# A change to a kernel

A Trainium2 kernel in Tile. Each change is traced through the code before it is run; then its result is given, and at the end why.

## The inputs

From the reference program:

~~~python
D_MODEL = 1024
BATCH = 1
SEQ = 256
DEPTH = 2
HEAD_DIM = 64
SWA_Q_HEADS = 8
SWA_KV_HEADS = 2
SWA_WINDOW = 128
MOBA_HEADS = 8
MOBA_BLOCK = 256
MOBA_TOPK = 3
MOBA_Q_CHUNK = 32
D_FF = 4 * D_MODEL
ROPE_THETA = 10000.0
NORM_EPS = 1e-6
NEG_INF = -1e30
SWA_Q_W = SWA_Q_HEADS * HEAD_DIM
SWA_KV_W = SWA_KV_HEADS * HEAD_DIM
MOBA_W = MOBA_HEADS * HEAD_DIM
IN_SPLITS = [SWA_Q_W, SWA_KV_W, SWA_KV_W, MOBA_W, MOBA_W, MOBA_W, D_MODEL, D_MODEL]
IN_W = int(sum(IN_SPLITS))
IN_OFFSETS = [int(o) for o in np.cumsum(IN_SPLITS)[:-1]]
_gather_bh = jax.vmap(jax.vmap(_take_blocks))
GRID_W = 64
CTX_LEN = 256
EPS = 1e-6
N_MIXERS = 3
POOL_SLOT, ATTN_SLOT, SGU_SLOT = 0, 1, 2
N_POOL_LAYERS = len(range(POOL_SLOT, DEPTH, N_MIXERS))
N_ATTN_LAYERS = len(range(ATTN_SLOT, DEPTH, N_MIXERS))
N_SGU_LAYERS = len(range(SGU_SLOT, DEPTH, N_MIXERS))
CTX_LAST_READER = max([i for i in range(DEPTH) if i % N_MIXERS == ATTN_SLOT], default=-1)
POOL_WINDOWS = (2, 4, 8, 16)
def setup_inputs(seed=0):
    out = dict(first_inputs(seed))
    for name, value in second_inputs(seed + 1).items():
        if name != "x":
            out[name + "_2"] = value
    return out
def setup_inputs(seed=0):
    import zlib
    import numpy as np
    out = dict(_drawn_inputs(seed))
    spreads = {}
    factors = {'rms_mix': 7.011,
     'q_norm_swa': 8.0,
     'k_norm_swa': 8.0,
     'q_norm_moba': 8.0,
     'k_norm_moba': 8.0,
     'swa_sinks': 8.0,
     'ctx_2': 3.568,
     'norm1_g_2': 8.0,
     'norm2_g_2': 5.165,
     'pool_b_2': 7.707,
     'pool_ls_2': 8.0,
     'attn_qg_2': 8.0,
     'attn_kg_2': 8.0,
     'moe_brg_2': 21.959,
     'moe_bre_2': 8.0}
    for name, (base, spread) in spreads.items():
        noise = np.random.default_rng([zlib.crc32(name.encode()), seed]).standard_normal(out[name].shape)
        drawn = base * np.exp(spread * noise) if base else spread * noise
        out[name] = __import__('jax').numpy.asarray(drawn.astype(out[name].dtype))
    for name, factor in factors.items():
        out[name] = (out[name] * factor).astype(out[name].dtype)
    return out
~~~

## The kernel

This version passes the check below. Parts that the changes do not touch are left out, as marked.

~~~python
from collections import deque
from contextlib import ExitStack
import heapq
import numpy as np
import concourse.bass as bass
import concourse.tile as tile
from concourse import mybir
from concourse._compat import with_exitstack
F32 = mybir.dt.float32
F32R = mybir.dt.float32r
F16 = mybir.dt.float16
BF16 = mybir.dt.bfloat16
I32 = mybir.dt.int32
AF = mybir.ActivationFunctionType
ALU = mybir.AluOpType
AX = mybir.AxisListType
PSUM = bass.MemoryType.PSUM
DRAM = bass.MemoryType.DRAM
P = 128
D = 1024
NK = D // P
EPS = 1e-6
NEG = -1e30
RATES = ((0.7, 0.7), (0.7, 0.7))
CTX_AT = 5
RAW = 5
EXTRA = 1
PAGES = 7
AHEAD = 2
NHL = 4
HP = 200
SLOTS = (96, 128)
TWO_PI = 6.283185307179586
def _consts():
    f = np.float32
    p = np.arange(P)
    c = {}
    ident = np.eye(P, dtype=f)
    causal = np.where(p[None, :] <= p[:, None], 0.0, NEG).astype(f)
    prev = np.where(p[None, :] > p[:, None], 0.0, NEG).astype(f)
    zero = np.zeros((P, P), f)
    inv = (f(10000.0) ** (-np.arange(32, dtype=f) / f(32))).astype(f)
    inv2 = (f(10000.0) ** (-np.arange(0, 32, 2, dtype=f) / f(32))).astype(f)
    t = np.arange(256)
    ang = np.stack([t // 64, t % 64], -1).astype(f)[..., None] * inv2
    cs = np.stack([np.cos(ang), np.sin(ang)], 1).astype(f)
    cs = np.repeat(cs[:, :, :, None, :], 2, axis=3).reshape(2, P, 2, 64).transpose(1, 0, 2, 3)
    less = (p[:, None] < p[None, :]).astype(f)
    tok = (p[:, None] + P * np.arange(4)[None, :]).astype(f)
    iota = np.broadcast_to(np.arange(P, dtype=f), (P, P))
    c["cst"] = np.ascontiguousarray(np.concatenate(
        [ident, np.broadcast_to(inv, (P, 32)), cs.reshape(P, 256), tok, iota], axis=1).astype(f))
    c["cst2"] = np.ascontiguousarray(np.concatenate([causal, prev, causal, causal, zero, causal, less], axis=1).astype(f))
    band = np.zeros((256, 4, 256), np.float64)
    for g, w in enumerate((2, 4, 8, 16)):
        for o in range(256):
            lo, hi = max(o - w // 2, 0), min(o + w // 2, 256)
            band[lo:hi, g, o] = 1.0 / (hi - lo)
            band[o, g, o] -= 1.0
    band = np.stack([band[0:P, :, 0:136], band[P:256, :, 120:256]], 1)
    band = band.reshape(P, 2, 2, 2, 136).transpose(2, 0, 1, 3, 4)
    c["band"] = np.ascontiguousarray(band.reshape(2, P, 544).astype(f))
    return c
class Kern:
    def __init__(s, ctx, tc, A, out, dbg=None):
        s.tc, s.nc, s.A, s.out = tc, tc.nc, A, out
        s.dbg = dbg or {}
        pool = lambda name, bufs=1, **kw: ctx.enter_context(tc.tile_pool(name=name, bufs=bufs, **kw))
        s.cp = pool("cp")
        s.wp = pool("wp")
        s.sp = pool("sp")
        s.ps = pool("ps", space=PSUM)
# ... lines 73 to 78 left out
    def nm(s, base):
        s.n += 1
        return f"{base}_{s.n}"
    def st(s, shape, dt=F32, tag=None, bufs=2):
        return s.sp.tile(shape, dt, name=s.nm(tag), tag=tag, bufs=bufs)
    def phase(s, name):
        s.nest(None)
        if s.ap_ctx:
            s.ap_ctx.__exit__(None, None, None)
        s.ap_ctx = s.tc.tile_pool(name=name, bufs=1) if name else None
        s.ap = s.ap_ctx.__enter__() if name else None
    def mid(s, name):
        if s.mid_ctx:
            s.mid_ctx.__exit__(None, None, None)
        s.mid_ctx = s.tc.tile_pool(name=name, bufs=1) if name else None
        if name:
            s.ctxx = s.mid_ctx.__enter__().tile([P, 2, D], F32, name="ctxx")
    def nest(s, name):
        if s.bp_ctx:
            s.bp_ctx.__exit__(None, None, None)
        s.bp_ctx = s.tc.tile_pool(name=name, bufs=1) if name else None
        s.bp = s.bp_ctx.__enter__() if name else None
    def bt(s, shape, dt=F32, tag=None, bufs=1):
        return s.bp.tile(shape, dt, name=s.nm(tag), tag=tag, bufs=bufs)
    def at(s, shape, dt=F32, tag=None, bufs=1):
        return s.ap.tile(shape, dt, name=s.nm(tag), tag=tag, bufs=bufs)
    def pt(s, tag, bufs):
        return s.ps.tile([P, 512], F32, name=s.nm(tag), tag=tag, bufs=bufs)
    def mm(s):
        return s.pt("mm", 3)
    def acc(s):
        return s.pt("acc", 4)
    def tr(s):
        return s.pt("tr", 1)
    def later(s, fn, delay):
        heapq.heappush(s.fq, (s.tick + delay, len(s.fq) + s.n, fn))
        s.n += 1
    def fill(s):
        s.tick += 1
        while s.fq and s.fq[0][0] <= s.tick:
            heapq.heappop(s.fq)[2]()
    def drain(s):
        while s.fq:
            heapq.heappop(s.fq)[2]()
    def mm3(s, ps, sH, sL, wH, wL, start, stop):
        mm = s.nc.tensor.matmul
        mm(ps, sH, wH, start=start, stop=False)
        mm(ps, sH, wL, start=False, stop=False)
        mm(ps, sL, wH, start=False, stop=stop)
    def rstd(s, ms, n):
        r = s.st([P, n], tag="rstd", bufs=6)
        s.nc.gpsimd.tensor_scalar(r, ms, EPS, 0.0, ALU.add, ALU.add)
        s.nc.gpsimd.tensor_tensor(r, r, s.nhalf[:, 0:1].to_broadcast([P, n]), ALU.pow)
        return r
    def plan(s):
        A = s.A
        L = []
        credit = [0.0]
        def w(key, parts, shape, rate=None):
            L.append(("w", key, parts, shape))
            credit[0] += s.rate if rate is None else rate
            while credit[0] >= 1 and pend:
                ada(*pend.popleft())
                credit[0] -= 1
        def kn(ap):
            return ap.rearrange("(k p) n -> p k n", p=P)
        def ada(m, j, q):
            src = A["w_ada"][m] if m < 2 else A["w_mod_2"][m - 2]
            L.append(("a", (m, j, q), [(None, kn(src[q * 256:(q + 1) * 256, j * D:(j + 1) * D]))], [P, 2, D]))
        S = s.dbg.get("sections", ("b10", "b11", "l0", "l1"))
# ... lines 149 to 158 left out
        def need(m, j):
            while pend and (m, j, 3) in pend:
                ada(*pend.popleft())
        def cols(key, src, c0, w0=512):
            for q in range(2):
                w(key + (q,), [(None, kn(src[q * 512:(q + 1) * 512, c0:c0 + w0]))], [P, 4, 512])
        def halves(key, src):
            for h in range(2):
                w(key + (h,), [(None, kn(src[:, h * 512:(h + 1) * 512]))], [P, 4, 512])
# ... lines 168 to 192 left out
        def moe(l):
            for e in range(16):
                for q in range(2):
                    w(("gu", l, e, q),
                      [(0, kn(A["moe_wg_2"][l, e][q * 512:(q + 1) * 512])),
                       (1, kn(A["moe_wu_2"][l, e][q * 512:(q + 1) * 512]))], [P, 4, 512])
                if e:
                    w(("wd", l, e - 1), [(None, kn(A["moe_wd_2"][l, e - 1]))], [P, 2, 1024])
            w(("wd", l, 15), [(None, kn(A["moe_wd_2"][l, 15]))], [P, 2, 1024])
# ... lines 202 to 214 left out
        s.nd = 0
        s.np_ = 0
        s.half = 0
        s.rawt = {}
        s.ready = deque()
        s.held = 0
        s.give(RAW)
    def page(s, shape, dt=F32):
        return s.wp.tile(shape, dt, name=s.nm("page"), tag="raw", bufs=PAGES)
    def hold(s, n):
        s.held += n
    def give(s, n):
        for _ in range(n):
            if s.held:
                s.held -= 1
            else:
                s.dma()
    def dma(s):
        if s.nd >= len(s.L):
            return
        if s.held:
            s.held -= 1
            return
        kind, key, parts, shape = s.L[s.nd]
        raw = s.page(shape)
        for where, src in parts:
            dst = raw if where is None else raw[:, :, where * 256:(where + 1) * 256]
            s.nc.sync.dma_start(dst, src)
        s.rawt[s.nd] = raw
        s.nd += 1
    def pump(s):
        kind, key, parts, shape = s.L[s.np_]
        if kind == "w":
            raw = s.rawt[s.np_]
            kh = shape[1] // 2
            sh = [P, kh, shape[2]]
            src = raw[:, s.half * kh:(s.half + 1) * kh]
            H = s.wp.tile(sh, F32R, name=s.nm("H"), tag="H", bufs=NHL)
            Lo = s.wp.tile(sh, F32R, name=s.nm("L"), tag="L", bufs=NHL)
            s.nc.scalar.copy(H, src)
            s.nc.vector.tensor_sub(Lo, src, H.bitcast(F32))
            s.ready.append((key + (s.half,), H, Lo))
            s.half ^= 1
            if s.half:
                return
        else:
            s.ada_piece(s.rawt[s.np_], *key)
        s.rawt.pop(s.np_)
        s.np_ += 1
        s.dma()
    def take(s, *key):
        while not s.ready:
            s.pump()
        k, H, Lo = s.ready.popleft()
        assert k == key, (k, key)
        while len(s.ready) < AHEAD and s.np_ < len(s.L):
            s.pump()
        return H, Lo
    def flush_ada(s, m, j):
        while (m, j) not in s.done:
            assert s.np_ < len(s.L) and s.L[s.np_][0] == "a", (m, j, s.L[s.np_][:2])
            s.pump()
    def ada_piece(s, raw, m, j, q):
        nc = s.nc
        vecs = [0] if m < 2 else ([1, 2] if (m == 2 or j < 2) else [1])
        if q == 0:
            s.aacc = {v: s.st([P, D], tag="aacc", bufs=3) for v in vecs}
        for v in vecs:
            a = s.aacc[v]
            for k in range(2):
                c = s.sc[:, 8 * v + 2 * q + k:8 * v + 2 * q + k + 1]
                if q == 0 and k == 0:
                    nc.scalar.activation(a, raw[:, k], AF.Copy, scale=c)
                else:
                    nc.vector.scalar_tensor_tensor(a, raw[:, k], c, a, ALU.mult, ALU.add)
        if q == 3:
            for v in vecs:
                r = s.st([P, 8], tag="ared", bufs=3)
                for h in range(2):
                    t = s.mm() if m == 0 and j < 2 else s.tr()
                    for i in range(4):
                        nc.tensor.transpose(t[:, i * P:(i + 1) * P], s.aacc[v][:, (4 * h + i) * P:(4 * h + i + 1) * P], s.ident)
                    if m == 0 and j < 2:
                        nc.vector.tensor_reduce(r[:, 4 * h:4 * h + 4], t.rearrange("p (a b) -> p a b", a=4), AX.X, ALU.add)
                        continue
                    for i in range(4):
                        o = s.st([P, P], tag="adump", bufs=1)
                        nc.scalar.activation(o, t[:, i * P:(i + 1) * P], AF.Copy, accum_out=r[:, 4 * h + i:4 * h + i + 1])
                b = s.bT[m // 2][:, (m % 2) * 48 + 8 * j:(m % 2) * 48 + 8 * j + 8]
                s.mod[m, v, j] = s.cp.tile([P, 8], F32, name=s.nm("mod"))
                nc.vector.tensor_add(s.mod[m, v, j], r, b)
            s.done.add((m, j))
    def a_col(s, m, v, which, g):
        a = s.st([P, 8], tag="acol", bufs=4)
        s.nc.vector.scalar_tensor_tensor(a, s.mod[m, v, which], 1.0, g, ALU.add, ALU.mult)
        return a
    def row(s, col, bufs=None, dst=None):
        if dst is not None:
            r = dst
        else:
            r = s.at([P, 2, D], tag="th", bufs=2)[:, 0] if bufs is None else s.bt([P, D], tag="row", bufs=bufs)
        for h in range(2):
            t = s.mm()
            for k in range(4):
                s.nc.tensor.transpose(t[:, k * P:(k + 1) * P], col[:, 4 * h + k:4 * h + k + 1].to_broadcast([P, P]), s.ident)
            s.nc.scalar.copy(r[:, h * 512:(h + 1) * 512], t)
        return r
    def row2(s, col, tag):
        r = [s.st([P, 512], tag=tag, bufs=2) for _ in range(2)]
        for h in range(2):
            t = s.mm()
            for k in range(4):
                s.nc.tensor.transpose(t[:, k * P:(k + 1) * P], col[:, 4 * h + k:4 * h + k + 1].to_broadcast([P, P]), s.ident)
            s.nc.scalar.copy(r[h], t)
        return r
    def setup(s):
        nc, A = s.nc, s.A
        q = nc.sync
        r8 = lambda ap: ap.rearrange("a (b c) -> (a b) c", c=P)
        rows = s.st([P, 3, P], tag="q1", bufs=2)
        nc.vector.memset(rows[:, 2], 0.0)
        rowc = s.st([8, P], tag="rowc", bufs=1)
        q.dma_start(rowc, r8(A["c"]))
        cst = s.cp.tile([P, A["cst"].shape[1]], F32, name="cst")
        q.dma_start(cst, A["cst"])
        s.x = s.cp.tile([P, 2, D], F32, name="x")
        s.plan()
        q.dma_start(s.x, s.dbg.get("x", A["x"])[0].rearrange("(t p) d -> p t d", p=P))
        q.dma_start(rows[0:96, 0], r8(A["b_ada"]))
        q.dma_start(rows[96:112, 0], r8(A["rms_mix"]))
        q.dma_start(rows[112:128, 0], r8(A["rms_mlp"]))
        o = 0
        def cut(w):
            nonlocal o
            o += w
            return cst[:, o - w:o]
        s.ident = cut(128)
        s.invf = cut(32)
        s.cs2 = cut(256).rearrange("p (t c d) -> p t c d", t=2, c=2)
        s.tok = cut(4)
        s.iota = cut(128)
        s.sc = s.cp.tile([P, 24], F32, name="sc")
        t = s.tr()
        nc.tensor.transpose(t[:, 0:8], rowc, s.ident[0:8, 0:8])
        nc.scalar.activation(s.sc[:, 0:8], t[:, 0:8], AF.Silu)
        s.nhalf = s.cp.tile([P, 1], F32, name="nhalf")
        nc.vector.memset(s.nhalf, -0.5)
        s.mod = {}
        s.done = set()
        cols = s.cp.tile([P, 3, P], F32, name="cols")
        s.bT = [cols[:, 0, 0:96], cols[:, 1, 0:96]]
        s.g_mix = [cols[:, 0, 96 + 8 * l:104 + 8 * l] for l in range(2)]
        s.g_mlp = [cols[:, 0, 112 + 8 * l:120 + 8 * l] for l in range(2)]
        s.g_n1 = [cols[:, 1, 96 + 8 * l:104 + 8 * l] for l in range(2)]
        s.g_n2 = [cols[:, 1, 112 + 8 * l:120 + 8 * l] for l in range(2)]
        s.pb = cols[:, 2, 24:32]
        s.pls = cols[:, 2, 32:40]
        def vec_cols(i):
            t = s.tr()
            nc.tensor.transpose(t[:, 0:P], rows[:, i], s.ident)
            nc.vector.tensor_copy(cols[:, i], t[:, 0:P])
        vec_cols(0)
        if s.L[0][1][0:2] == (0, 0):
            s.flush_ada(0, 1)
        q.dma_start(rows[8:16, 2], r8(A["c_2"]))
        q.dma_start(rows[16:24, 2], A["c_ctx_2"].rearrange("(b c) -> b c", c=P))
        q.dma_start(rows[24:32, 2], A["pool_b_2"][0].rearrange("a (b c) -> (a b) c", c=P))
        q.dma_start(rows[32:40, 2], r8(A["pool_ls_2"]))
        q.dma_start(rows[0:96, 1], r8(A["b_mod_2"]))
        q.dma_start(rows[96:112, 1], r8(A["norm1_g_2"]))
        q.dma_start(rows[112:128, 1], r8(A["norm2_g_2"]))
        c2 = [s.st([P, 384], tag="q2", bufs=2) for _ in range(2)] + [s.st([P, P], tag="q3", bufs=2)]
        for i in range(3):
            q.dma_start(c2[i], A["cst2"][:, 384 * i:min(384 * i + 384, 896)])
        pos = s.cp.tile([P, 2], I32, name="pos")
        q.dma_start(pos, A["positions"].rearrange("o (t p) -> p (o t)", p=P), allow_slow_non_contiguous=True)
        s.gains = s.cp.tile([P, 4, 2, 64], F32, name="gains")
        for i, n in enumerate(("q_norm_swa", "k_norm_swa", "q_norm_moba", "k_norm_moba")):
            q.dma_start(s.gains[:, i], A[n].partition_broadcast(P))
        s.gain2 = s.cp.tile([P, 2, 64], F32, name="gain2")
        q.dma_start(s.gain2[:, 0:1], A["attn_qg_2"].partition_broadcast(P))
        q.dma_start(s.gain2[:, 1:2], A["attn_kg_2"].partition_broadcast(P))
        s.sink = s.cp.tile([P, 2, 8], F32, name="sink")
        q.dma_start(s.sink, A["swa_sinks"].partition_broadcast(P))
        def rest():
# ... lines 400 to 402 left out
            s.identb = s.cp.tile([P, P], BF16, name="identb")
            nc.vector.tensor_copy(s.identb, s.ident)
            s.maskb = [None, None]
            for i in range(2):
                s.maskb[i] = s.cp.tile([P, 384], BF16, name=f"maskb{i}")
                nc.vector.tensor_copy(s.maskb[i], c2[i])
            s.less16 = s.cp.tile([P, P], F16, name="less16")
            nc.vector.tensor_copy(s.less16, c2[2])
            s.ones16 = s.cp.tile([P, P], F16, name="ones16")
            nc.vector.memset(s.ones16, 1.0)
            s.im8 = s.cp.tile([P, 4], F32, name="im8")
            nc.vector.tensor_scalar(s.im8, s.iota[:, 0:4], -8.0, None, ALU.add)
            s.iotam = s.cp.tile([P, P], F32, name="iotam")
            nc.vector.tensor_scalar(s.iotam, s.iota, -1024.0, None, ALU.add)
            s.nsink = s.cp.tile([P, 2, 8], F32, name="nsink")
            nc.vector.tensor_scalar(s.nsink, s.sink, -1.0, None, ALU.mult)
            posf = s.cp.tile([P, 2], F32, name="posf")
            nc.vector.tensor_copy(posf, pos)
            ang = s.st([P, 512], tag="q4", bufs=2)[:, 0:64].rearrange("p (a b) -> p a b", a=2)
            for t in range(2):
                nc.vector.tensor_scalar(ang[:, t], s.invf, posf[:, t:t + 1], None, ALU.mult)
            s.cossin = s.cp.tile([P, 2, 2, 32], F32, name="cossin")
            C1 = 6.28125
            C2 = float(np.float32(np.float32((TWO_PI - C1) * 2 ** 20).astype(np.int64) / 2 ** 20))
            C3 = TWO_PI - C1 - C2
            M = 12582912.0
            for i, (sh, add) in enumerate(((0.25, TWO_PI / 4), (0.0, 0.0))):
                kk = s.st([P, 512], tag="q3", bufs=2)[:, 0:64].rearrange("p (a b) -> p a b", a=2)
                nc.vector.tensor_scalar(kk, ang, 1.0 / TWO_PI, sh, ALU.mult, ALU.add)
                nc.vector.tensor_scalar(kk, kk, M, None, ALU.add)
                nc.vector.tensor_scalar(kk, kk, M, None, ALU.subtract)
                r = s.st([P, 512], tag="q1", bufs=2)[:, 0:64].rearrange("p (a b) -> p a b", a=2)
# ... lines 435 to 442 left out
    def norm_rows(s, x_t):
        nc = s.nc
        sq = s.st([P, D], tag="xn", bufs=2)
        ss = s.st([P, 1], tag="ss", bufs=4)
        nc.scalar.activation(sq, x_t, AF.Square, scale=1.0 / 32, accum_out=ss)
        r = s.rstd(ss, 1)
        xn = s.st([P, D], tag="xn", bufs=2)
        nc.vector.tensor_scalar(xn, x_t, r, None, ALU.mult)
        return xn
    def norm_T(s, *a):
        with s.tc.high_priority(offset=HP):
            s.norm_T_(*a)
# ... lines 455 to 471 left out
    def hl(s, tag="hT"):
        return s.at([P, 8, 256], F32R, tag=tag + "H"), s.at([P, 8, 256], F32R, tag=tag + "L")
    def hl4(s):
        u = s.page([P, 2, 4, 256], F32R)
        return u[:, 0], u[:, 1]
    def rope_tables(s, l):
        nc = s.nc
        CG = s.bt([P, 4, 2, 64], tag="CG")
        SG = s.bt([P, 4, 2, 64], tag="SG")
        for i in range(4):
            g = s.gains[:, i, l].rearrange("p (h w) -> p h w", h=2)
            for t in range(2):
                for tab, j in ((CG, 0), (SG, 1)):
                    nc.vector.tensor_mul(tab[:, i, t].rearrange("p (h w) -> p h w", h=2), g,
                                         s.cossin[:, t, j][:, None, :].to_broadcast([P, 2, 32]))
        return CG, SG
    def head_rstd(s, src, nh):
        nc = s.nc
        ss = s.st([P, 8], tag="hss", bufs=4)
        for h in range(nh):
            o = s.st([P, P], tag="adump", bufs=1)
            nc.scalar.activation(o[:, 0:64], src[:, h * 64:(h + 1) * 64], AF.Square, scale=0.125, accum_out=ss[:, h:h + 1])
        return s.rstd(ss[:, 0:nh], nh)
    def head_norm(s, src, nh):
        nc = s.nc
        n = nh * 64
        r = s.head_rstd(src, nh)
        qn = s.st([P, 512], tag="q2", bufs=2)
        nc.vector.tensor_mul(qn[:, 0:n].rearrange("p (h d) -> p h d", d=64), src.rearrange("p (h d) -> p h d", d=64),
                             r[:, :, None].to_broadcast([P, nh, 64]))
        return qn
    def head_rope(s, qn, nh, CG, SG, w, dst, psum=False):
        nc = s.nc
        n = nh * 64
        v = lambda t: t[:, 0:n].rearrange("p (h d) -> p h d", d=64)
        qc = s.st([P, 512], tag="q3", bufs=2)
        qs = s.st([P, 512], tag="q1", bufs=2)
        (nc.vector if psum else nc.gpsimd).tensor_mul(v(qc), v(qn), CG[:, None, :].to_broadcast([P, nh, 64]))
        nc.vector.tensor_mul(v(qs), v(qn), SG[:, None, :].to_broadcast([P, nh, 64]))
        hv = lambda t: t[:, 0:n].rearrange("p (a b w) -> p a b w", b=2, w=w)
        c, sn, d = hv(qc), hv(qs), hv(dst)
        nc.vector.tensor_sub(d[:, :, 0], c[:, :, 0], sn[:, :, 1])
        nc.vector.tensor_add(d[:, :, 1], c[:, :, 1], sn[:, :, 0])
    def block1(s, l):
        nc = s.nc
        s.flush_ada(l, 1)
        H, Lo = s.hl()
# ... lines 519 to 526 left out
        CG, SG = s.rope_tables(l)
        qT = s.bt([P, 8, 256], tag="qT")
        kT = s.bt([P, 6, 256], tag="kT")
# ... lines 530 to 532 left out
        o = [s.hl4() for _ in range(2)]
        def to_T(rows, pairs, dst, t):
            ps = s.acc()
            for i, (c0, j) in enumerate(pairs):
                nc.tensor.transpose(ps[:, i * P:(i + 1) * P], rows[:, c0:c0 + P], s.ident)
            j0 = pairs[0][1]
            nc.scalar.copy(dst[:, j0:j0 + len(pairs), t * P:(t + 1) * P],
                           ps[:, 0:len(pairs) * P].rearrange("p (a b) -> p a b", b=P))
        qs = {}
        def qk(ps, t, nh, gi, c0):
            src = ps[:, c0:c0 + nh * 64]
            dst = s.st([P, 512], tag="q4", bufs=2)
# ... lines 545 to 617 left out
        H, Lo = s.hl()
# ... lines 619 to 625 left out
            def post(t):
                r = s.st([P, 512], tag="q1", bufs=2)
                m = s.st([P, 512], tag="q2", bufs=2)
                nc.scalar.activation(m, ps[t], AF.Relu)
                nc.scalar.activation(r, m, AF.Square)
                pt = s.tr()
                for f in range(4):
                    nc.tensor.transpose(pt[:, f * P:(f + 1) * P], r[:, f * P:(f + 1) * P], s.ident)
                v = pt.rearrange("p (a b) -> p a b", b=P)
                d = uH[:, :, t * P:(t + 1) * P]
                nc.scalar.copy(d, v)
                nc.vector.tensor_sub(uL[:, :, t * P:(t + 1) * P], v, d.bitcast(F32))
# ... lines 638 to 662 left out
        def down(i, u):
            uH, uL = u
            for h in range(2):
                s.proj([y[0][h], y[1][h]], uH, uL, ("dn", l, i, h), 2, 2, first=i == 0, last=i == 7)
# ... lines 667 to 678 left out
        for t in range(2):
            for h in range(2):
# ... lines 681 to 684 left out
                s.residual(s.x[:, t, h * 512:(h + 1) * 512], y[t][h], gt[:, h * 512:(h + 1) * 512])
    def proj(s, ps, H, Lo, key, kk, n, post=None, first=True, last=True, k0=0, tmajor=False):
        if not isinstance(H, list):
            H, Lo = [H[:, :, t * P:(t + 1) * P] for t in range(2)], [Lo[:, :, t * P:(t + 1) * P] for t in range(2)]
        nt = len(ps)
        def part(i, t, w):
            for k in range(kk):
                kx = k0 + kk * i + k
                s.mm3(ps[t], H[t][:, kx], Lo[t][:, kx], w[0][:, k], w[1][:, k],
                      first and i == 0 and k == 0, last and i == n - 1 and k == kk - 1)
            s.fill()
            if post and i == n - 1:
                post(t)
        kt = lambda i: key + (i,) if n == 2 else key + (i // 2, i % 2)
        if tmajor:
            ws = [s.take(*kt(i)) for i in range(n)]
            for t in range(nt):
                for i in range(n):
                    part(i, t, ws[i])
        else:
            for i in range(n):
                w = s.take(*kt(i))
                for t in range(nt):
                    part(i, t, w)
    def residual(s, *a):
        with s.tc.high_priority(offset=HP):
            s.residual_(*a)
    def residual_(s, x, ps, g, fast=True):
        m = s.st([P, 512], tag="q3", bufs=2)
        s.nc.vector.tensor_mul(m, ps, g)
        (s.nc.vector if fast else s.nc.gpsimd).tensor_add(x, x, m)
    def attn_units(s, l, br, qT, kT, v, oH, oL, qs):
        nc = s.nc
        pts, sms, ops = {}, {}, {}
        def S(h):
            b = (h % 2) * 64
            kp = (0 if (h // 4) == (h % 2) else 1) if br == 0 else 2 + h // 2
            q = qT[b:b + 64, 4 * br + h // 2]
            k = kT[b:b + 64, kp]
            ps = s.acc()
            nc.tensor.matmul(ps[:, 0:384], s.identb, s.maskb[br], start=True, stop=False, skip_group_check=True)
            nc.tensor.matmul(ps[:, 0:128], q[:, 0:128], k[:, 0:128], start=False, stop=False, skip_group_check=True)
            nc.tensor.matmul(ps[:, 128:384], q[:, 128:256], k, start=False, stop=True, skip_group_check=True)
            sm = s.bt([P, 384], tag="sm", bufs=2)
            mx = s.st([P, 2], tag="mx", bufs=4)
            nc.vector.tensor_reduce(mx[:, 0:1], ps[:, 0:128], AX.X, ALU.max, negate=True)
            nc.vector.tensor_reduce(mx[:, 1:2], ps[:, 128:384], AX.X, ALU.max, negate=True)
            nb = s.st([P, 2], tag="nb", bufs=4)
            nc.vector.tensor_mul(nb, mx, qs[:, :, h])
            if br == 0:
                nc.vector.tensor_scalar(nb, nb, s.nsink[:, l, h:h + 1], None, ALU.min)
            den = s.st([P, 2], tag="den", bufs=4)
            for t, c in ((0, slice(0, 128)), (1, slice(128, 384))):
                nc.scalar.activation(sm[:, c], ps[:, c], AF.Exp, bias=nb[:, t:t + 1], scale=qs[:, t, h:h + 1],
                                     accum_out=den[:, t:t + 1])
            if br == 0:
                es = s.st([P, 2], tag="es", bufs=4)
                nc.scalar.activation(es, nb, AF.Exp, bias=s.sink[:, l, h:h + 1])
                nc.vector.tensor_add(den, den, es)
            nc.vector.reciprocal(den, den)
            for t, c in ((0, slice(0, 128)), (1, slice(128, 384))):
                nc.scalar.activation(sm[:, c], sm[:, c], AF.Copy, scale=den[:, t:t + 1])
            sms[h] = sm
        def T(h):
            ps = s.acc()
            sm = sms.pop(h)
            for i in range(3):
                nc.tensor.transpose(ps[:, i * P:(i + 1) * P], sm[:, i * P:(i + 1) * P], s.ident)
            p = s.bt([P, 384], tag="pT", bufs=2)
            nc.scalar.copy(p, ps[:, 0:384])
            pts[h] = p
# ... lines 756 to 769 left out
        def unit(i):
            if i < 8:
                S(i)
            if 1 <= i < 9:
                T(i - 1)
            if i >= 2:
                O(i - 2)
        return [lambda i=i: unit(i) for i in range(10)]
    def mod_rows(s, x_t, Ar, Sr, eng=None):
        nc = s.nc
        sq = s.st([P, D], tag="xn", bufs=2)
        ss = s.st([P, 1], tag="ss", bufs=4)
        nc.scalar.activation(sq, x_t, AF.Square, scale=1.0 / 32, accum_out=ss)
        r = s.rstd(ss, 1)
        h = s.bt([P, D], tag="hrow", bufs=2)
        for b in range(2):
            c = slice(b * 512, (b + 1) * 512)
            nc.vector.scalar_tensor_tensor(h[:, c], x_t[:, c], r, Ar[:, c], ALU.mult, ALU.mult)
            (eng or nc.vector).tensor_add(h[:, c], h[:, c], Sr[:, c])
        return h
    def lat_rows(s):
        r = [s.at([P, 2, D], tag="hT" + h) for h in "HL"]
        s.xrows = [s.row(s.a_col(2, 1, 1, s.g_n1[0]), dst=r[0][:, 0]), s.row(s.mod[2, 1, 0], dst=r[0][:, 1])]
        s.xrows += s.pool_rows(1)
        s.xrows += [s.row(s.a_col(2, 1, 4, s.g_n2[0]), dst=r[1][:, 0]), s.row(s.mod[2, 1, 3], dst=r[1][:, 1])]
    def pool_rows(s, v):
        nc = s.nc
        lg = s.st([P, 8], tag="acol", bufs=4)
        nc.vector.tensor_mul(lg, s.pls, s.mod[2, v, 2])
        bl = s.st([P, 8], tag="acol", bufs=4)
        nc.vector.tensor_mul(bl, s.pb, lg)
        return [s.row(lg, 2), s.row(bl, 2)]
    def pool_mix(s, X, v):
# ... lines 803 to 808 left out
        if v == 2:
            LG, BL = s.pool_rows(v)
# ... lines 811 to 849 left out
        def hs(t):
            h = s.mod_rows(X[:, t], Ar, Sr, nc.gpsimd if t and v == 2 else None)
            nc.sync.dma_start(s.hD[(t0 + t) * P:(t0 + t + 1) * P], h)
            return h
        s.lg0 = s.st([P, 2, 20], tag="lg0", bufs=1)
        s.logits(0, hs, 2, s.lg0)
    def slots0(s, t0, al, before=(), slot0=None):
        nc = s.nc
        C, cap = SLOTS[0], float(s.cap[0])
        _, M, w = s.route(s.lg0, 2, al)
        M16 = s.cp.tile([P, 2, 16], F16, name=s.nm("M16"))
# ... lines 861 to 864 left out
        for j in range(2):
# ... lines 866 to 877 left out
            for t in range(2):
                Q = al([P, C], tag="Q", bufs=2)
# ... lines 880 to 886 left out
        slot = s.cp.tile([P, 48], F32, name=s.nm("slot"))[0:C]
# ... lines 888 to 891 left out
        key = s.cp.tile([P, 2, 2], F32, name=s.nm("key"))
# ... lines 893 to 896 left out
    def pre0_ctx(s):
        s.flush_ada(2, 4)
        s.hD = s.dp.tile([512, D], F32, name="hD")
        s.cD = s.dp.tile([256, D], F32, name="cD")
        s.mD = s.dp.tile([512, D], F32, name="mD")
# ... lines 902 to 905 left out
        s.ovg = s.cp.tile([P, 4, 16], F32, name="ovg")
        s.key15 = {}
        X = s.at([P, 2, D], tag="th", bufs=2)
# ... lines 909 to 913 left out
        s.slot_c, s.M16_c, _ = s.slots0(2, s.bt)
    def first_hot(s, vals, mx, nt, tag, al):
        nc = s.nc
        eq = s.st([P, nt, 4], tag="fh", bufs=2)
        nc.vector.tensor_tensor(eq, vals, mx[:, :, None].to_broadcast([P, nt, 4]), ALU.is_ge)
        i8 = s.im8[:, None, :].to_broadcast([P, nt, 4])
        nc.vector.tensor_mul(eq, eq, i8)
        mn = s.st([P, nt], tag="fm", bufs=2)
        nc.vector.tensor_reduce(mn, eq, AX.X, ALU.min)
        oh = al([P, nt, 4], tag=tag)
        nc.vector.tensor_tensor(oh, i8, mn[:, :, None].to_broadcast([P, nt, 4]), ALU.is_equal)
        return oh
    def route(s, lg, nt, al):
        nc = s.nc
        sm = lambda tag, *sh: al([P, nt, *sh], tag="rt_" + tag)
# ... lines 929 to 958 left out
        M = []
# ... lines 960 to 965 left out
    def ranks(s, M16, nt, n, al, before=()):
        nc = s.nc
        ps = s.tr()
        v = ps[:, 0:(nt + 1) * n].rearrange("p (t n) -> p t n", n=n)
        for t in range(nt + 1):
            ms = [(s.ones16, m) for m in before]
            ms += [(s.less16 if j == t else s.ones16, M16[:, j]) for j in range(min(t, nt - 1) + 1)]
            for i, (lhs, m) in enumerate(ms):
                nc.tensor.matmul(v[:, t], lhs, m, start=i == 0, stop=i == len(ms) - 1)
        r = al([P, nt + 1, n], tag="rank")
        nc.vector.tensor_copy(r, v)
        return r
    def overflow(s, cnt, cap):
        nc = s.nc
        mx = s.st([P, 1], tag="ovm", bufs=2)
        nc.vector.tensor_reduce(mx, cnt, AX.X, ALU.max)
        fl = s.st([P, 1], I32, tag="ovi", bufs=2)
        nc.vector.tensor_scalar(fl, mx, float(cap), None, ALU.is_gt)
        return fl
    def dense_rest(s, l, fl, hD, ovg, Xs, rows, bank, bigp, big, tmpp, tmp):
        nc, A = s.nc, s.A
        v = nc.values_load(fl[0:1, 0:1], min_val=0, max_val=1)
# ... lines 988 to 1028 left out
    def hidden(s, hid, ps, gate):
        nc = s.nc
        a = s.bt([P, 256], tag="sil", bufs=2)[0:ps.shape[0]]
        nc.scalar.activation(a, ps[:, 0:256], AF.Silu)
        nc.vector.scalar_tensor_tensor(hid, ps[:, 256:512], gate, a, ALU.mult, ALU.mult)
    def hid_T(s, hid, n=P):
        nc = s.nc
        pt = s.tr()
        for k in range(2):
            nc.tensor.transpose(pt[:, k * n:(k + 1) * n], hid[:, k * P:(k + 1) * P], s.ident[0:n, 0:n])
        hH = s.bt([P, 256], F32R, tag="hidH", bufs=2)[:, 0:2 * n]
        hL = s.bt([P, 256], F32R, tag="hidL", bufs=2)[:, 0:2 * n]
        nc.scalar.copy(hH, pt[:, 0:2 * n])
        nc.vector.tensor_sub(hL, pt[:, 0:2 * n], hH.bitcast(F32))
        return hH, hL
    def gate_up(s, l, e, xH, xL):
        ps = s.mm()[0:xH.shape[2]]
        for q in range(4):
            wH, wL = s.take("gu", l, e, q // 2, q % 2)
            for k in range(2):
                kx = 2 * q + k
                s.mm3(ps, xH[:, kx], xL[:, kx], wH[:, k], wL[:, k], kx == 0, kx == 7)
        return ps
# ... lines 1052 to 1072 left out
    def layer0(s):
# ... lines 1074 to 1090 left out
        slot, _, cnt = s.slots0(0, s.at, [s.M16_c[:, t] for t in range(2)], s.slot_c)
# ... lines 1092 to 1103 left out
        def gather(e):
            g = gat[e % 3]
            nc.gpsimd.indirect_dma_start(out=g, out_offset=None, in_=hD[:, :],
                                         in_offset=bass.IndirectOffsetOnAxis(ap=idx[:, e:e + 1], axis=0),
                                         bounds_check=511, oob_is_err=False)
            xT[e] = g
        def T(e):
            g = xT[e]
            H = s.bt([P, 8, C], F32R, tag="gH", bufs=2)
            Lo = s.bt([P, 8, C], F32R, tag="gL", bufs=2)
            for b in range(2):
                ps = s.acc()
                for k in range(4):
                    nc.tensor.transpose(ps[:, k * C:(k + 1) * C], g[:, (4 * b + k) * P:(4 * b + k + 1) * P], s.ident[0:C, 0:C])
                v = ps[:, 0:4 * C].rearrange("p (a b) -> p a b", b=C)
                nc.scalar.copy(H[:, 4 * b:4 * b + 4], v)
                nc.vector.tensor_sub(Lo[:, 4 * b:4 * b + 4], v, H[:, 4 * b:4 * b + 4].bitcast(F32))
            xT[e] = (H, Lo)
        def last():
            QT = s.bt([P, 2, 4, P], F32R, tag="QT15")[0:C]
            for e in range(2):
                ps = s.tr()
                for i, t in enumerate((2, 3, 0, 1)):
                    Q = s.at([P, C], tag="Q", bufs=2)
                    nc.vector.tensor_scalar(Q, s.iota[:, 0:C], s.key15[t // 2 * 2][:, t % 2, e:e + 1], None, ALU.is_equal)
                    nc.tensor.transpose(ps[0:C, i * P:(i + 1) * P], Q, s.ident)
                nc.scalar.copy(QT[:, e], ps[0:C].rearrange("p (a b) -> p a b", a=4))
            return QT
        def add_mD(t, y):
            nc.sync.dma_start(y, mD[t * P:(t + 1) * P])
            for b in range(2):
                c = slice(b * 512, (b + 1) * 512)
                nc.vector.tensor_mul(y[:, c], y[:, c], g2[t // 2][b])
                (nc.vector if t > 1 else nc.gpsimd).tensor_add(Xs[t][:, c], Xs[t][:, c], y[:, c])
        def down(e, hd):
# ... lines 1139 to 1144 left out
            if e >= 14:
                y = s.page([P, 2, D], F32R)
                yH, yL = y[0:C, 0], y[0:C, 1]
                for b in range(2):
                    c = slice(b * 512, (b + 1) * 512)
                    nc.scalar.copy(yH[:, c], ps[b][0:C])
                    nc.vector.tensor_sub(yL[:, c], ps[b][0:C], yH[:, c].bitcast(F32))
                return yH, yL
            y = s.bt([P, D], tag="ysb", bufs=2)[0:C]
            nc.scalar.copy(y[:, 0:512], ps[0][0:C])
            nc.scalar.copy(y[:, 512:1024], ps[1][0:C])
            nc.gpsimd.indirect_dma_start(out=mD[:, :], out_offset=bass.IndirectOffsetOnAxis(ap=idx[:, e:e + 1], axis=0),
                                         in_=y, in_offset=None, bounds_check=511, oob_is_err=False, compute_op=ALU.add)
        gather(0)
        gather(1)
        g2 = [s.row2(s.mod[2, 1, 5], "q2"), s.row2(s.mod[2, 2, 5], "q4")]
        T(0)
        hd = None
        for e in range(16):
            ps = s.gate_up(0, e, *xT.pop(e))
            hid = s.bt([P, 256], tag="hid", bufs=2)[0:C]
            s.hidden(hid, ps, slot[:, 16 + e:17 + e])
            if e + 2 < 16:
                gather(e + 2)
            if e == 14:
                QT = last()
# ... lines 1171 to 1182 left out
        def fin(t):
            for b in range(2):
                c = slice(b * 512, (b + 1) * 512)
                ps = s.mm()
                for e in range(2):
                    for i in range(2):
                        nc.tensor.matmul(ps, QT[:, e, (t + 2) % 4], yy[e][i][:, c], start=e == 0 and i == 0, stop=e == 1 and i == 1)
                s.residual(Xs[t][:, c], ps, g2[t // 2][b], t > 1 or b == 0)
        s.fin = fin
    def attention2(s):
        nc, A = s.nc, s.A
        s.flush_ada(3, 1)
        while s.held:
            s.pump()
        cH, cL, H, Lo = [s.page([P, 8, 256], F32R) for _ in range(4)]
        Ac = s.a_col(3, 2, 1, s.g_n1[1])
        for t in range(2):
            s.fin(2 + t)
            s.norm_T(s.ctxx[:, t], Ac, s.mod[3, 2, 0], cH, cL, t)
        Ac = s.a_col(3, 1, 1, s.g_n1[1])
        for t in range(2):
            s.fin(t)
            s.norm_T(s.x[:, t], Ac, s.mod[3, 1, 0], H, Lo, t)
        s.phase("l1a")
        CG = s.at([P, 2, 2, 64], tag="CG")
        SG = s.at([P, 2, 2, 64], tag="SG")
        for i in range(2):
            for tab, j in ((CG, 0), (SG, 1)):
                nc.vector.tensor_mul(tab[:, i], s.cs2[:, :, j], s.gain2[:, i][:, None, :].to_broadcast([P, 2, 64]))
        kT = s.at([P, 4, 512], tag="kT")
        v = s.at([P, 4, 256], tag="v")
        qsc = s.at([P, 2, 16], tag="qsc")
        def to_T(rows, c0s, dst):
            ps = s.acc()
            for i, c0 in enumerate(c0s):
                nc.tensor.transpose(ps[:, i * P:(i + 1) * P], rows[:, c0:c0 + P], s.ident)
            nc.scalar.copy(dst, ps.rearrange("p (a b) -> p a b", b=P))
        ps = [s.mm(), s.mm(), s.acc(), s.acc()]
        def kpost(i):
            nc.scalar.copy(v[:, i], ps[i][:, 256:512])
            kn = s.head_norm(ps[i][:, 0:256], 4)
            dst = s.st([P, 512], tag="q4", bufs=2)
            if i < 2:
                nc.vector.tensor_mul(dst[:, 0:256].rearrange("p (h d) -> p h d", d=64),
                                     kn[:, 0:256].rearrange("p (h d) -> p h d", d=64),
                                     s.gain2[:, 1:2].to_broadcast([P, 4, 64]))
            else:
                s.head_rope(kn, 4, CG[:, 1, i - 2], SG[:, 1, i - 2], 16, dst)
            nc.vector.tensor_copy(dst[:, 256:320], dst[:, 0:64])
            s.later(lambda: to_T(dst, (0, 128, 64, 192), kT[:, :, i * P:(i + 1) * P]), 3)
        cols = lambda T: [T[:, :, t * P:(t + 1) * P] for t in range(2)]
        s.proj(ps, cols(cH) + cols(H), cols(cL) + cols(Lo), ("qkv", 2), 2, 4, kpost, tmajor=True)
        s.give(2)
        s.nest("l1s")
        qT = s.bt([P, 8, 256], tag="qT")
        for c in range(2):
            pq = [s.mm(), s.mm()]
            def qpost(t, pq=pq, c=c):
                r = s.head_rstd(pq[t], 8)
                nc.gpsimd.tensor_scalar(qsc[:, t, 8 * c:8 * c + 8], r, 0.125, 0.0, ALU.mult, ALU.add)
                dst = s.st([P, 512], tag="q4", bufs=2)
                s.head_rope(pq[t], 8, CG[:, 0, t], SG[:, 0, t], 16, dst, True)
                s.later(lambda: to_T(dst, (0, 128, 256, 384), qT[:, 4 * c:4 * c + 4, t * P:(t + 1) * P]), 3)
            s.proj(pq, H, Lo, ("qkv", c), 2, 4, qpost)
        s.give(2)
        s.drain()
        oH_, oL_ = s.hl()
        o = [(oH_[:, 4 * i:4 * i + 4], oL_[:, 4 * i:4 * i + 4]) for i in range(2)]
        sms, pts, ops = {}, {}, {}
        slot = {(0, 0): 0, (0, 1): 2, (0, 2): 1, (0, 3): 3, (1, 0): 3, (1, 1): 0, (1, 2): 2, (1, 3): 1}
        def S(h):
            b = (h % 2) * 64
            q, k = qT[b:b + 64, h // 2], kT[b:b + 64, slot[h % 2, h // 4]]
            for t in range(2):
                ps = s.acc()
                nc.tensor.matmul(ps, q[:, t * P:(t + 1) * P], k, start=True, stop=True)
                mx = s.st([P, 2], tag="mx", bufs=4)
                nc.vector.tensor_reduce(mx[:, 0:1], ps, AX.X, ALU.max, negate=True)
                nc.vector.tensor_mul(mx[:, 1:2], mx[:, 0:1], qsc[:, t, h:h + 1])
                den = s.st([P, 2], tag="den", bufs=4)
                sm = s.st([P, 512], tag="q3" if t else "q1", bufs=2)
                nc.scalar.activation(sm, ps, AF.Exp, bias=mx[:, 1:2], scale=qsc[:, t, h:h + 1], accum_out=den[:, 0:1])
                nc.vector.reciprocal(den[:, 1:2], den[:, 0:1])
                nc.scalar.activation(sm, sm, AF.Copy, scale=den[:, 1:2])
                sms[h, t] = sm
        def T(h):
            p = s.bt([P, 4, 256], tag="pT4", bufs=2)
            for t in range(2):
                ps = s.acc()
                sm = sms.pop((h, t))
                for i in range(4):
                    nc.tensor.transpose(ps[:, i * P:(i + 1) * P], sm[:, i * P:(i + 1) * P], s.ident)
                d = p[:, :, t * P:(t + 1) * P]
                pv = ps.rearrange("p (a b) -> p a b", b=P)
                nc.scalar.copy(d, pv)
            pts[h] = p
        def O(h):
            b = (h % 2) * 64
            if h % 2 == 0:
                ops[h // 2] = s.mm()
            ps = ops[h // 2]
            p = pts.pop(h)
# ... lines 1285 to 1287 left out
            if h % 2:
                oH, oL = o[h // 8]
                i = h // 2 % 4
                nc.scalar.copy(oH[:, i], ps[:, 0:256])
                nc.vector.tensor_sub(oL[:, i], ps[:, 0:256], oH[:, i].bitcast(F32))
        for i in range(18):
# ... lines 1294 to 1301 left out
        for i in range(2):
            for h in range(2):
                s.proj([y[0][h], y[1][h]], o[i][0], o[i][1], ("wo", i, h), 2, 2, first=i == 0, last=i == 1)
        g1 = s.row2(s.mod[3, 1, 2], "q2")
        for t in range(2):
            for h in range(2):
                s.residual(s.x[:, t, h * 512:(h + 1) * 512], y[t][h], g1[h])
    def layer1(s):
        nc, A = s.nc, s.A
        if "ctx" in s.dbg:
            s.phase(None)
            s.mid(None)
            s.fin = lambda t: None
            s.hold(4)
            s.mid("ctx")
# ... lines 1317 to 1325 left out
        hD = s.dp.tile([256, D], F32, name="hD1")
        s.nest("l1r")
        Ar, Sr = s.row(s.a_col(3, 1, 4, s.g_n2[1]), 2), s.row(s.mod[3, 1, 3], 2)
        hr = []
        def hs(t):
            h = s.mod_rows(s.x[:, t], Ar, Sr)
            nc.gpsimd.dma_start(hD[t * P:(t + 1) * P], h)
            hr.append(h)
            return h
        lg = s.at([P, 2, 20], tag="lg")
        s.logits(1, hs, 2, lg)
        ohg, M, w = s.route(lg, 2, s.at)
        gates = s.at([P, 2, 16], tag="gates")
        tmp = s.at([P, 2, 16], tag="tmp16")
        nc.vector.tensor_mul(gates, M[0], w[0][:, :, None].to_broadcast([P, 2, 16]))
# ... lines 1341 to 1356 left out
        Q = s.at([P, 2, 4, P], F32R, tag="Q1")
# ... lines 1358 to 1377 left out
        ps = s.tr()
# ... lines 1379 to 1385 left out
        QT = s.bt([P, 2, 4, P], F32R, tag="QT")
# ... lines 1387 to 1411 left out
        def scatter(g):
            yH, yL = yg.pop(g)
            for t in range(2):
                for b in range(2):
                    nc.tensor.matmul(out[t][b], QT[:, t, g], yH[:, b], start=g == 0, stop=False)
                    nc.tensor.matmul(out[t][b], QT[:, t, g], yL[:, b], start=False, stop=g == 3)
# ... lines 1418 to 1437 left out
    def dump(s, name, ap):
        if name in s.dbg.get("dump", ()):
            s.nc.gpsimd.dma_start(s.A["d_" + name], ap)
@with_exitstack
def tile_kernel(ctx, tc, A, out, dbg=None):
    if True:
        s = Kern(ctx, tc, A, out, dbg)
        S = s.dbg.get("sections", ("b10", "b11", "l0", "l1"))
# ... lines 1446 to 1462 left out
_INS = ["x", "c", "positions", "rms_mix", "rms_mlp", "w_ada", "b_ada", "w_in", "q_norm_swa", "k_norm_swa",
# ... lines 1464 to 1467 left out
def kernel(**inputs):
# ... lines 1469 to 1474 left out
    for n, a in feed.items():
        arrays[f"in_{n}_dram"] = a
        A[n] = nc.dram_tensor(f"in_{n}_dram", a.shape, mybir.dt.from_np(a.dtype), kind="ExternalInput").ap()
    out = nc.dram_tensor("out_0_dram", (1, 256, D), F32, kind="ExternalOutput").ap()
# ... lines 1479 to 1483 left out
~~~

## The check

Each version is built for the chip and then run in the instruction-level simulator with its race detector on. The run must end, and the outputs must be finite and agree with the reference within bounds. A version can fail by a data race, a semaphore race, a deadlock, NaN or inf, wrong values, a read of memory that it has not written, or a refusal by the build. The simulator fills memory that was never written with NaN and refuses most reads of bytes that still belong to an earlier tile. Tile gives a tile its slot at its first write; tiles of one tag take their slots in the order in which the code first writes them, while other ready work may be reordered; a deadlock over slots is found when the kernel is built. The race detector takes semaphore waits and drains, with what follows from them, as order. Queue order serves between TensorE's matmuls and transposes, except in the row-tile case below; on another engine it does not order a compute instruction's write after an earlier compute instruction's read, whatever the distance. It also counts as data races, when nothing orders them, two engines on one PSUM bank and 32-partition quadrant, reads included; two matmuls from different row tiles of one tiling mode into one bank and quadrant; and two Pool instructions in which different Q7 cores both read or both write the same 16 partitions, the cores being counted from each operand's start partition. A wait on an engine's compute instruction covers its earlier compute instructions. Most reads of SBUF or PSUM bytes last written under another tensor's name are refused, padding included.

## Change 1, to the kernel above

~~~diff
--- before.py
+++ after.py
@@ -24,10 +24,10 @@
 RATES = ((0.7, 0.7), (0.7, 0.7))
 CTX_AT = 5
 RAW = 5
-EXTRA = 1
-PAGES = 7
+EXTRA = 2
+PAGES = 8
 AHEAD = 2
-NHL = 4
+NHL = 3
 HP = 200
 SLOTS = (96, 128)
 TWO_PI = 6.283185307179586
~~~

### Trace

1. The diff, hunk by hunk.
   - `EXTRA = 2`: its readers are in left-out lines.
   - `PAGES = 8`: tag "raw" in `s.wp` gets one more slot of up to [P, 4, 512] fp32.
   - `NHL = 3`: tags "H" and "L" in `s.wp` go from four slots each to three.
   - No shape, operand, PSUM tag or engine is altered.

2. Space. A page is 4·512·4 = 8192 bytes per partition, so "raw" grows by 8192. An H tile has `kh = shape[1] // 2`: for the page shapes printed, [P, 2, 512] or [P, 1, 1024], so 4096 bytes, and L has the same. Losing one slot of each frees 2·4096 = 8192. The pool's net growth is 0 bytes, so there is no space fault here.

3. Pages. `s.give(RAW)` starts five stream pages, and `pump` calls `s.dma()` once per finished page. Layer-side pages come from `hl4` (two in `block1`) and from the four `s.page([P, 8, 256], F32R)` in `attention2`, as far as the printed lines go. Where EXTRA is given or held is left out, so the exact count cannot be formed. One more slot against one more EXTRA does not by itself show a shortage, and nothing further is claimed.

4. H/L in the ordinary `proj` loop. `take` pops one entry, then `while len(s.ready) < AHEAD` pumps until two are ready. Live at the first trip: w0 taken, w1 and w2 ready, three slots. At the next trip w1 is taken and w3 is pumped; w3's `s.nc.scalar.copy(H, src)` waits for w0's slot. The last reader of w0 is `part(0, nt-1)`, whose matmuls precede w1's and do not need w3. The slot comes free. A middle trip and the last repeat this, so three slots suffice there, with less slack.

5. H/L in `gate_up`. Each q takes one pair and uses it in six matmuls before the next `take`. At most one pair is in use and two are ahead, and the oldest is freed without anything newer. This closes as in step 4.

6. The `tmajor` branch: `ws = [s.take(*kt(i)) for i in range(n)]`. It is called by `s.proj(ps, cols(cH) + cols(H), ..., ("qkv", 2), 2, 4, kpost, tmajor=True)`, so n = 4 and nt = 4. All of w0..w3 are taken before any matmul. The loop is `for t in range(nt): for i in range(n): part(i, t, ws[i])`, so w0 is read at t = 0, 1, 2 and 3 and is freed only after `part(0, 3)`. With three slots, w0, w1 and w2 fill them, and w3's H copy waits for `part(0, 3)`. With four slots w3 had its own, and only the read-ahead pairs waited.

7. Question: can the scheduler run `part(0..2, 1)`, `part(0..2, 2)` and `part(0..2, 3)` early, free w0 and so give w3 a slot? The data allow it, since the ps tiles are distinct. The slot order must be checked as well: `ps = [s.mm(), s.mm(), s.acc(), s.acc()]`, so ps[2] and ps[3] have tag "acc", and their first writes are `part(0, 2)` and `part(0, 3)`.

8. What is first written under "acc" before them? At t = 0, i = 3, `part` calls `s.fill()` at tick T and then `kpost(0)`, which ends with `s.later(lambda: to_T(...), 3)`, due at T+3. `part(0, 1)` fills at T+1, `part(1, 1)` at T+2 and `part(2, 1)` at T+3, which pops `to_T`. Its `ps = s.acc()` tile gets its first transpose there, in code order before `part(0, 2)` and `part(0, 3)`. Tiles of one tag are first written in code order, so ps[3] may not be written before that transpose.

9. Closing the chain: the transpose reads `dst`, made by `kpost(0)` from ps[0]. ps[0] is complete only after `part(3, 0)`, which reads w3. w3 needs w0's slot, which needs `part(0, 3)`, the first write of ps[3], which follows the transpose. This is a cycle. The suspicion of step 7 is therefore not closed by reordering; ps[1] under "mm" may advance, but that frees nothing.

10. Other callers with `tmajor` in left-out lines are not judged. No new engine access or PSUM sharing arises from the diff, so no race is added.

11. Weighing: the page count is open but shows no fault, and space is neutral. The cycle through w3, ps[0], the `to_T` tile, ps[3] and w0 holds for every order that Tile may choose, and it is met while slots are assigned at build. The forecast is a deadlock over the "H" slots in `attention2`.

Verdict before the run: it deadlocks (chance of passing: 5 in 100).

### Result

The version deadlocked.

~~~text
DeadlockException: Deadlock detected!
Tile H_3502_14143 (needed by I-14145, InstTensorCopy from kernel.py::254) is waiting for a slot of tag 'H' of pool 'wp' (bufs=3); all of that tag's slots are held by H_3431_13894, H_3433_13904, H_3500_14139.
Tile page_3509_14157 (needed by I-14158, InstDMACopy from kernel.py::242) is waiting for a slot of tag 'raw' of pool 'wp' (bufs=8); all of that tag's slots are held by page_3373_13677, page_3378_13699, page_3435_13908, page_3437_13921, page_3438_13922, page_3439_13923, page_3440_13924, page_3504_14147.
If the tiles on a line above must be live at the same time, raise bufs= for their tag or give some of them another tag.
  line 1479, in kernel: with tile.TileContext(nc) as tc:
~~~

## Trying a fix

Steps 6 to 9 found it. `H_3502_14143` is w3 of the tmajor call, and H_3431, H_3433 and H_3500 are w0, w1 and w2, holding all three slots of `NHL = 3`. page_3509 is stuck behind that. Weight-major order keeps all three changed constants.

~~~diff
--- before.py
+++ after.py
@@ -1230,7 +1230,7 @@
                 s.head_rope(kn, 4, CG[:, 1, i - 2], SG[:, 1, i - 2], 16, dst)
             nc.vector.tensor_copy(dst[:, 256:320], dst[:, 0:64])
-            s.later(lambda: to_T(dst, (0, 128, 64, 192), kT[:, :, i * P:(i + 1) * P]), 3)
+            s.later(lambda: to_T(dst, (0, 128, 64, 192), kT[:, :, i * P:(i + 1) * P]), 2)
         cols = lambda T: [T[:, :, t * P:(t + 1) * P] for t in range(2)]
-        s.proj(ps, cols(cH) + cols(H), cols(cL) + cols(Lo), ("qkv", 2), 2, 4, kpost, tmajor=True)
+        s.proj(ps, cols(cH) + cols(H), cols(cL) + cols(Lo), ("qkv", 2), 2, 4, kpost)
         s.give(2)
         s.nest("l1s")
~~~

Each weight pair now serves all four outputs before the next is used, so w0 frees its slot without w3. The four `kpost` calls move together; delay 2 puts `to_T` of tile 0 before `kpost(2)` asks for a third "q4" tile with two slots. The "acc" tag needs at most four tiles there. Space is unchanged. The page count, which rests on left-out uses of `EXTRA`, remains the main risk, along with hidden weight uses in layer 1. Chance of passing: 82 in 100.

The patched version passed the check.

The run confirms that three "H" slots serve this call once w0 is finished before w3 is asked for; the patched version was not run on a chip. The patch cures the fault and keeps the three constants. It gives up the token-major order, in which the first `kpost` calls stood among the other tiles' matmuls. The delay of 2 was not tested alone. "page_3509 is stuck behind that" is likely, not shown.

## Why change 1 failed

The deciding rule is Tile's: tiles of one tag are first written in the order in which the code writes them. It keeps ps[3] behind the `to_T` tile, so the reread of w0 cannot move ahead of w3. The shortage of slots is the message's own. Before the change, `NHL = 4` gave w3 a slot of its own, so none of the call's own matmuls waited for w0's slot; only the read-ahead pairs did. The build stops here, so there is no program.

The trace in hindsight. Steps 6 to 9 decided it, and the cause is the one reported. Their tick count holds on a recount, and so does the space total of step 2.

Step 3 is false in its list: "Layer-side pages come from `hl4` (two in `block1`) and from the four" leaves out `down` in `layer0`, which has `y = s.page([P, 2, D], F32R)` for `e >= 14`. The page count that step 3 left open is settled by the patched version: it passed with `PAGES = 8` and `EXTRA = 2`. Step 10 left other `tmajor` callers unjudged; if left-out lines hold any, the same run shows no deadlock there with `NHL = 3`.

To carry over. When a buffer count is cut, look for a caller that asks for more tiles than there are slots left before it has finished with the first, then check whether the consumers of the tile that waits gate the first tile's last read, by data or through another tag's first-write order.
